# A change to a kernel

A Trainium2 kernel in raw Bass. Each change is traced through the code before it is run; then its result is given, and at the end why.

## The inputs

From the reference program:

~~~python
D_MODEL = 1024
BATCH = 1
SEQ = 512
DEPTH = 1
HEAD_DIM = 64
N_META = 16
BLOCK = 128
NEG_INF = -1e30
SWA_WINDOW = 128
SWA_Q_HEADS = 8
SWA_KV_HEADS = 2
SWA_GROUP = SWA_Q_HEADS // SWA_KV_HEADS
FOX_HEADS = 8
LRU_WIDTH = D_MODEL // 2
LRU_BLOCKS = 8
LRU_BLOCK_DIM = LRU_WIDTH // LRU_BLOCKS
CONV_WIDTH = 4
LRU_C = 8.0
REL_BUCKETS = 32
REL_MAX_DIST = 128
D_FF = ((-(-8 * D_MODEL // 3)) + 255) // 256 * 256
N_BRANCH = 3
SPLIT_SIZES = (
    SWA_Q_HEADS * HEAD_DIM,
    SWA_KV_HEADS * HEAD_DIM,
    SWA_KV_HEADS * HEAD_DIM,
    FOX_HEADS * HEAD_DIM,
    FOX_HEADS * HEAD_DIM,
    FOX_HEADS * HEAD_DIM,
    FOX_HEADS,
    LRU_WIDTH,
    LRU_WIDTH,
    N_BRANCH * D_MODEL,
)
IN_COLS = sum(SPLIT_SIZES)
M_HEADS = 4
M_HEAD_DIM = 128
M_WIDTH = M_HEADS * M_HEAD_DIM
CHUNK = 64
D_HEADS = 4
D_HEAD_DIM = 64
D_V_DIM = 2 * D_HEAD_DIM
D_WIDTH = D_HEADS * D_V_DIM
ROPE_THETA = 500000.0
ROPE_DIM = D_HEAD_DIM // 4
Q_BLOCK = 128
N_GROUPS = 4
TOP_K = 2
EPS = 1e-6
def setup_inputs(seed=0):
    out = dict(first_inputs(seed))
    for name, value in second_inputs(seed + 1).items():
        if name != "x":
            out[name + "_2"] = value
    return out
def setup_inputs(seed=0):
    import zlib
    import numpy as np
    out = dict(_drawn_inputs(seed))
    spreads = {}
    factors = {'norm_mix': 3.549,
     'swa_sinks': 64.0,
     'lru_b_r': 8.0,
     'lru_b_i': 8.0,
     'norm1_w_2': 4.739,
     'b_igate_2': 193.353,
     'conv_b_2': 52.608,
     'mlstm_norm_w_2': 18.208,
     'q_norm_w_2': 7.626,
     'k_norm_w_2': 8.0,
     'lam_q1_2': 50.616,
     'lam_k1_2': 50.544,
     'lam_q2_2': 8.0,
     'lam_k2_2': 6.194,
     'subln_w_2': 16.701,
     'b_rg_2': 20.962,
     'b_re_2': 26.088,
     'norm2_w_2': 4.766}
    for name, (base, spread) in spreads.items():
        noise = np.random.default_rng([zlib.crc32(name.encode()), seed]).standard_normal(out[name].shape)
        drawn = base * np.exp(spread * noise) if base else spread * noise
        out[name] = __import__('jax').numpy.asarray(drawn.astype(out[name].dtype))
    for name, factor in factors.items():
        out[name] = (out[name] * factor).astype(out[name].dtype)
    return out
~~~

## The kernel

This version passes the check below. Parts that the changes do not touch are left out, as marked.

~~~python
from contextlib import ExitStack
import numpy as np
import concourse.bass as bass
from concourse import mybir
F32 = mybir.dt.float32
F32R = mybir.dt.float32r
BF16 = mybir.dt.bfloat16
I32 = mybir.dt.int32
U32 = mybir.dt.uint32
ALU = mybir.AluOpType
ACT = mybir.ActivationFunctionType
AX_X = mybir.AxisListType.X
P = 128
D = 1024
KC = D // P
S = 512
# ... lines 17 to 44 left out
CW = dict(ident=P, halves=P, rope_swap=P, dist_mask=SKEW, inv_freq=1, onehot=SKEW, strict=P, expert=NE,
# ... lines 46 to 52 left out
def constants():
    c = np.zeros((P, CTOT), np.float32)
    r = np.arange(P)
    c[:, CO["ident"]:CO["ident"] + P] = np.eye(P)
# ... lines 57 to 80 left out
    at, col = 0, {}
    for rows, start in ((ROWS_A, 0), (ROWS_B, P)):
        at = start
# ... lines 84 to 91 left out
    def __call__(self, ins, k=1):
# ... lines 93 to 97 left out
def plan_dense():
    slabs, groups, bank_of, uses = [], {}, {}, [0] * 8
    turn = [0]
    def slab(name, kind, outs, banks=4):
        n = len(slabs)
        gs = []
        for o in outs:
            if kind == "W" and name[0] == "ffo":
# ... lines 106 to 113 left out
        slabs.append(dict(name=name, kind=kind, outs=gs, n=n))
    def feat(name, c0, n, meta):
        return [(name, c, h) if meta else (name, c) for c in range(c0, c0 + n) for h in range(2 if meta else 1)]
# ... lines 117 to 152 left out
    for i in range(FC // 2):
        slab(("ffo", i), "W", feat("ffo", 0, 8, False) if i == FC // 2 - 1 else [])
# ... lines 155 to 205 left out
def softmax_units(kind, tiles):
    units = []
    for pair in range(4):
        for i in range(NB):
# ... lines 210 to 214 left out
            for lo, hi in zip(cuts, cuts[1:]):
                for side in range(2):
# ... lines 217 to 219 left out
                    if kind == "fox":
                        values = [(0, tiles["vm"][h // 4][:, DH * (h % 4):DH * (h % 4) + DH])]
                        values += [(M + P * j, tiles["v"][:, j, DH * h:DH * h + DH]) for j in range(i + 1)]
                        bias = tiles["bias"][:, h, 0:own]
                    else:
                        if i == 0:
                            values = [(0, tiles["vm"][:, vcol]), (M, tiles["v"][:, 0, vcol])]
                        else:
                            values = [(0, tiles["v"][:, i - 1, vcol]), (P, tiles["v"][:, i, vcol])]
                        bias = tiles["bias"][:, h, BAND - (own - first):BAND]
                    keys = tiles["k"][half, pair, first:own] if kind == "fox" else tiles["k"][half, first:own]
                    units.append(dict(kind=kind, pair=pair, side=side, i=i, h=h, q=tiles["q"][half, pair, P * i:P * i + P],
                                      k=keys[:, lo:hi], L=hi - lo,
                                      mask=(own - P - lo) if kind == "fox" and hi == own - first else None,
                                      bias=bias[:, lo:hi], start=lo == 0, end=hi == own - first,
                                      values=[(o - lo, v) for o, v in values if lo <= o < hi]))
    return units
def shared_events():
    mean = dict(ms=1, root=1, rms=1)
# ... lines 239 to 245 stand in the diff
                   ("m2", dict(oh=2, ol=2, merged=KC, hi=KC, lo=KC))]),
    ]
    out = {}
    for family, stages in families:
        before = {}
        for tag, events in stages:
            for event, n in events.items():
                out[f"{tag}_{event}"] = (f"{family}_{event}", before.get(event, 0))
                before[event] = before.get(event, 0) + n
    for chain, events in CHAINS.items():
        n = 0
        for event, count in events:
            out[event] = (chain, n)
            n += count
    return out
CHAINS = dict(
    act_steps=[("rms1", NB + 1), ("umh_ready", 1), ("identb_ready", 1), ("lam_exp", 1), ("forget_ln", 1),
               ("lru_tanh", 4), ("lru_sqrt", 4), ("f_hi", FC), ("lam_exps", 1),
               ("if_ln", 1), ("if_g4", 1), ("if_ready", 1), ("sincos", 2), ("ml_absden", 4), ("df_out", 4),
               ("xtm_copied", 8), ("h2t_copied", 4), ("choice_exp", 1), ("g2_even", 1)],
    dve_steps=[("cols", 1), ("um_ready", 1), ("uml_ready", 1), ("ul_ready", KC),
               ("lam_abs", 1), ("lru_cols", 1), ("cols_b", 1), ("stage_ready", 8), ("conv_ready", 4), ("cum_ready", 2), ("lru_psum_read", 4), ("lru_scanned", 4), ("lru_done", 4),
               ("ada_summed", 24), ("mod_ready", 1), ("lam_prod", 2), ("h_final", 8), ("if_cum", 1),
               ("if_guard", 1), ("if_negm", 1), ("angles", 1), ("router_scaled", 1), ("ml_h", 4), ("ml_gated", 4), ("qk_roped", 8), ("df_normed", 4),
               ("group_gap", 1), ("choice_gap", 1), ("choices", 1), ("spots_ready", 1),
               ("overflow_ready", 1), ("tokens_ready", 1), ("choice_weights", 1), ("g2_odd", 1)],
# ... lines 272 to 279 left out
def build_program(nc, a, out):
    ctx = ExitStack()
    with ctx:
        sems, shared = {}, dict(SHARED)
        def S_(name):
            name = shared.get(name, (name, 0))[0]
            if name not in sems:
                sems[name] = ctx.enter_context(nc.semaphore(name))
            return sems[name]
        def when(name, value):
            return S_(name), shared.get(name, (name, 0))[1] + value
        base = (nc.sbuf_base + 63) // 64 * 64
        KB = 1024
        def at(name, kb, shape, dt=F32):
            return nc.alloc_sbuf_tensor_at(name, [P] + list(shape), dt, offset=int(base + kb * KB))[:]
        cst = at("cst", 0, [CTOT])
        ones = at("ones", 5.5, [P])
        small = at("small", 6.0, [256])
# ... lines 298 to 305 left out
        hT = at("hT", 8.5, [KC, S])
# ... lines 307 to 316 left out
        W0 = 99
# ... lines 318 to 337 left out
        fl4 = at("fl4", Z0 + 24.75, [4, T])
        bd = at("bd", Z0 + 33, [2, C1, P])
        cbias = at("cbias", Z0, [8, T])
        Sb = at("Sb", Z0 + 16.5, [4, 400])
        PT = at("PT", Z0 + 22.75, [2, 4 * P])
        merged = at("merged", Z0 + 26.75, [KC, S])
        OH = at("OH", Z0 + 43.1875, [C1, S], F32R)
        g1a = at("g1a", Z0 + 51.1875, [2, S])
        vt = at("vt", Z0 + 51.1875, [T])
        g1b = at("g1b", W0 + 24, [2, S])
        g2a = at("g2a", W0 + 28, [2, S])
        g2b = at("g2b", W0 + 36.8125, [4, S])
        FH = at("FH", W0, [FC, S], F32R)
        FL_ = at("FLo", W0 + 44, [FC, S], F32R)
        ftmp = at("ftmp", W0 + 88, [2, S])
        araw = at("araw", W0 + 92, [ARAW, SLAB])
        AHu = at("AHu", W0 + 47.5, [KC, S], F32R)
        ALu = at("ALu", W0 + 63.5, [KC, S], F32R)
        nout1 = at("nout1", W0 + 8, [2, S])
# ... lines 357 to 363 stand in the diff
        vm = at("vm", W0 + 40, [NB, W1])
        vd = at("vd", W0 + 48, [NB, W1])
        cos = at("cos", W0 + 56, [S])
        sin = at("sin", W0 + 58, [S])
        ifr = at("ifr", W0 + 60, [7, S])
        mM = at("mM", W0 + 74, [2, S])
        mG = at("mG", W0 + 103, [2, S])
        mMd = at("mMd", W0 + 78, [2, S])
        mE = at("mE", W0 + 82, [2, S])
        mS = at("mS", W0 + 86, [2, S])
        den = at("den", W0 + 90, [2, S])
        hsqm = at("hsqm", W0 + 94, [C1, S])
        posi = at("posi", W0 + 74, [S], I32)
        ang = at("ang", W0 + 76, [4, S])
        qsq = at("qsq", W0 + 74, [4, S])
        rt = at("rt", W0 + 86, [2, S])
        dP = at("dP", W0 + 60, [2, 2, S])
        dPT = at("dPT", W0 + 68, [2, S])
        hsqd = at("hsqd", W0 + 74, [C1, S])
# ... lines 383 to 407 left out
        both = at("both", T0 + 4.75, [NB, NE])
# ... lines 409 to 416 left out
        r4 = at("r4", R0 + 9.75, [32, NB])
        r8 = at("r8", R0 + 10.25, [16, 2, NB])
        later = at("later", R0 + 10.75, [NE])
        gd = at("gd", R0 + 10.875, [NB, NG])
        ge = at("ge", R0 + 10.9375, [NB, NG])
        gc = at("gc", R0 + 11, [NB, NG])
        gh = at("gh", R0 + 11.0625, [NB, NG])
        eover = at("eover", R0 + 11.125, [NOV + 1], I32)
        tok = at("tok", R0 + 11.25, [NPAIR], U32)
        wtab = at("wtab", R0 + 11.375, [NPAIR])
        tokover = at("tokover", 111.625, [2], U32)
        notin = at("notin", 111.65625, [2])
        thr = at("thr", R0 + 11.5, [2, 7])
        places = at("places", R0 + 11.5625, [2, NE])
        gaps = at("gaps", 111.375, [NPAIR])
        spot = at("spot", 111.5, [NPAIR])
        psum = ctx.enter_context(nc.psum_tensor("psum", [P, 8 * 512], F32))[:]
        def bank(b, n=512, at_=0):
            return psum[:, 512 * b + at_:512 * b + at_ + n]
# ... lines 436 to 442 stand in the diff
        wr = K("dist_mask", KC * (NG + NE)).rearrange("p (k n) -> p k n", k=KC)
        ada_acc = [K("dist_mask", 256), K("onehot", 256)]
        vfm = [K("dist_mask", 256), K("onehot", 256)]
        def col(name, c=0, n=1):
            return pcol[:, COL[name] + c:COL[name] + c + n]
        h2_dram = nc.dram_tensor("h2_rows", (S, D), F32, kind="Internal").ap()
        gs_dram = nc.dram_tensor("gain_shift", (2, D), F32, kind="Internal").ap()
        cum_dram = nc.dram_tensor("forget_sums", (8 * T,), F32, kind="Internal").ap()
        max_dram = nc.dram_tensor("running_max", (4, 2 * S), F32, kind="Internal").ap()
        skew = nc.dram_tensor("skew", (P * 8 * SKEW,), F32, kind="Internal").ap()
        def slab_dmas(s, dst):
            name = s["name"]
            k, i = name[0], name[1]
            def kview(w, n, nk=KC):
                return dst[:, 0:nk * n].rearrange("p (k n) -> p k n", k=nk), w.rearrange("(k p) n -> p k n", p=P)
            def cols(w, c0, n):
                return [kview(w[:, c0:c0 + n], n)]
            w1, w2 = a["w_in"][0], a["w_in_2"][0]
            if k == "qa":
# ... lines 462 to 478 left out
            if k == "ffo":
# ... lines 480 to 526 left out
        def freed(eng, g):
            b, used = BANK[g]
            eng.wait_ge(*when(f"bank_free{b}", used + 1))
        def merged_at(eng, tag, it):
            if it < KC:
                freed(eng, (("branch" if tag == "m1" else "branch2", 0), it))
# ... lines 533 to 537 left out
        fox = softmax_units("fox", dict(q=QO[:, 1], k=kf, v=vf, vm=vfm, bias=cbias))
        parts = fox + softmax_units("swa", dict(q=QO[:, 0], k=ka, v=va, vm=vam, bias=sbias))
        N_FOX, N_PARTS = len(fox), len(parts)
        steps = []
        for n in range(0, N_PARTS, 2):
            u = parts[n]
            t = n + 2 if u["end"] else n + 3
            steps.append(dict(n=n, qk=n, t=t, pv=t + 1, last=u["end"] and u["i"] == NB - 1, **u))
# ... lines 546 to 633 left out
        def _(sp):
            sp.dma_start(ident, a["const"][:, CO["ident"]:CO["ident"] + P]).then_inc(S_("ident_landed"), 16)
# ... lines 636 to 693 left out
        def _(pool):
# ... lines 695 to 718 left out
            for n in range(KC):
                freed(pool, ("ffo", n))
            pool.dma_start(posi, a["positions_2"][0].partition_broadcast(P)).then_inc(S_("pos_landed"), 16)
            pool.wait_ge(*when("ada_used", 24))
            for w, c0, n in ((a["w_rg_2"], 0, NG), (a["w_re_2"], NG, NE)):
                pool.dma_start(wr[:, :, c0:c0 + n], w[0].rearrange("(k p) n -> p k n", p=P)).then_inc(S_("router_landed"), 16)
# ... lines 725 to 785 left out
        def _(act):
            chain = Count(S_("act_chain"))
            def link(ins):
                chain(ins)
                act.wait_ge(chain.sem, chain.n)
            fed = [0]
            def feed(h):
                while fed[0] <= min(h, last_h):
# ... lines 794 to 799 left out
                    nc.scalar.activation(WH[:, fed[0] % HL, 0:w], raw[:, fed[0] % RAW, 0:w], ACT.Copy
# ... lines 801 to 810 left out
            def token_root(t):
                act.wait_ge(*when(f"x_landed{t}", 16))
                link(nc.scalar.activation(xs[:, t, :], xin[:, t, :], ACT.Square, accum_out=stat[:, t:t + 1]))
# ... lines 814 to 817 left out
            link(nc.scalar.activation(xms[0:M, :], xm[0:M, :], ACT.Square, accum_out=stat[0:M, 4:5]))
# ... lines 819 to 824 left out
            nc.scalar.activation(AHt[:, :, 0:M], utmp[:, 0, 0:KC * M].rearrange("p (k n) -> p k n", k=KC), ACT.Copy
                                 ).then_inc(S_("umh_ready"), 1)
            for c in range(KC):
                act.wait_ge(*when("us_ready", c + 1))
                nc.scalar.activation(AHm[:, c, :], bank(4 + c % 4), ACT.Copy, scale=col("norm_mix", c)).then_inc(S_("uh_ready"), 1)
            act.wait_ge(*when("ident_landed", 16))
            nc.scalar.activation(identb, ident, ACT.Copy).then_inc(S_("identb_ready"), 1)
# ... lines 832 to 834 left out
            def copy_out(g, dst, src, scale=1.0, func=ACT.Copy):
# ... lines 836 to 846 left out
            def mix_piece(at_):
# ... lines 848 to 853 left out
                if at_ in t_at:
# ... lines 855 to 861 left out
                    nc.scalar.activation(PT[:, :, 0:n], psum[:, 512 * 5:512 * 7].rearrange("p (m n) -> p m n", m=2)[:, :, 0:n], ACT.Copy
# ... lines 863 to 866 left out
                        act.wait_ge(*when("mix_scored", n + 1))
                        for m in (n,) if parts[n]["start"] else (n - 2, n):
                            p = Sb[:, m % 4, 0:parts[m]["L"]]
                            nc.scalar.activation(p, p, ACT.Exp, scale=-1.0, bias=peak, accum_out=stat[:, 20 + m % 4:21 + m % 4]
                                                 ).then_inc(S_("mix_exp"), 1)
                        if parts[n]["kind"] == "swa":
                            h = parts[n]["h"]
                            nc.scalar.activation(stat[:, 24 + n % 4:25 + n % 4], sinkb[:, h:h + 1], ACT.Exp, bias=peak
                                                 ).then_inc(S_("swa_sink"), 1)
                if at_ in pv_at and steps[pv_at[at_]]["last"]:
                    w = steps[pv_at[at_]]
                    act.wait_ge(*when("mix_pv", pv_at[at_] + 1))
                    if w is steps[-1]:
                        nc.scalar.activation(OH[:, C1 - 1, :], bank(7), ACT.Copy).then_inc(S_("m1_oh"), 1)
                        return
                    nc.scalar.activation(QO[:, 1 if w["kind"] == "fox" else 0, w["pair"], :], bank(7), ACT.Copy
                                         ).then_inc(S_("mix_out"), 1)
            def final_squares(n0, n1):
                for n in range(n0, n1):
# ... lines 886 to 894 stand in the diff
            def norm_split(tag, shift):
                o = 52 if tag == "n_one" else 44
                root(tag, stat[:, o:o + 4], stat[:, o - 4:o])
                for n in range(KC):
                    act.wait_ge(*when(tag + "_normed", n + 1))
                    if shift is None:
                        ins = nc.scalar.activation(AH[:, n, :], nout[:, n % 2, :], ACT.Copy)
                    else:
                        ins = nc.scalar.activation(AH[:, n, :], nout[:, n % 2, :], ACT.Identity, bias=shift[:, n:n + 1])
                    ins.then_inc(S_(tag + "_hi"), 1)
            def first_ffn():
                h = SLAB_OF[("ffg", 0)]["h"]
                feed(h + 1)
                root("n_ffn", stat[:, 44:48], stat[:, 40:44])
                act.wait_ge(*when("n_ffn_bc", 1))
                nc.scalar.activation(rT, bank(5), ACT.Copy).then_inc(S_("r_copied"), 1)
                def normed(n0, n1):
                    for n in range(n0, n1):
                        act.wait_ge(*when("n_ffn_normed", n + 1))
                        nc.scalar.activation(AH[:, n, :], nout1[:, n % 2, :], ACT.Copy).then_inc(S_("n_ffn_hi"), 1)
                def gate(c):
                    freed(act, ("ffg", c))
# ... lines 917 to 924 left out
            def split_outputs(b, src, needs, chunks=C1):
                for sem_name, value in needs:
                    act.wait_ge(*when(sem_name, value))
                for c in range(chunks):
                    nc.scalar.activation(OH[:, c, :], src[:, c, :], ACT.Copy).then_inc(S_("m1_oh"), 1)
            def split_outputs2(b, src, needs):
                for sem_name, value in needs:
                    act.wait_ge(*when(sem_name, value))
                nc.scalar.activation(OH2, src, ACT.Copy).then_inc(S_("m2_oh"), 1)
            def split_merged(tag, src, last_gate, n0):
                act.wait_ge(*when("dense_ready", GROUPS[SLAB_OF[last_gate]["outs"][-1]] + 1))
                for n in range(n0, n0 + 4):
                    merged_at(act, tag, (2 if tag == "m1" else 1) * KC + n)
                    nc.scalar.activation(AH[:, n, :], src(n), ACT.Copy, scale=0.5).then_inc(S_(tag + "_hi"), 1)
# ... lines 939 to 947 left out
            def gates_sums():
                act.wait_ge(*when("if_g", 1))
                link(nc.scalar.activation(ifr[0:4, 4, :], bank(6)[0:4], ACT.Copy))
                nc.scalar.activation(ifr[0:4, 2, :], bank(7)[0:4], ACT.Copy).then_inc(S_("if_g4"), 1)
            def gates_guard():
# ... lines 953 to 955 left out
                nc.scalar.activation(small[:, 80:96], bank(5, 16), ACT.Copy).then_inc(S_("if_ready"), 1)
# ... lines 957 to 971 left out
            def head_square(tag, c, src, dst, ready_name):
                act.wait_ge(*when(ready_name, c + 1))
                nc.scalar.activation(dst[:, c, :], src[:, c, :], ACT.Square).then_inc(S_(tag + "_squared"), 1)
            def qk_square(c):
                g = ("qd", c) if c < C1 else ("kd", c - C1)
                freed(act, g)
# ... lines 978 to 981 left out
                nc.scalar.activation(qsq[:, c % 4, :], qkd[:, c // C1, c % C1, :], ACT.Square).then_inc(S_("qk_squared"), 1)
# ... lines 983 to 992 left out
            def diff_pt_copy(n):
# ... lines 994 to 997 left out
                nc.scalar.activation(dPT[:, n % 2, 0:L], bank(6, L), ACT.Copy).then_inc(S_("df_pt_copied"), 1)
            def diff_out(h):
                act.wait_ge(*when("df_pv", 4 * h + 4))
                nc.scalar.activation(qkd[:, 0, h, :], bank(7), ACT.Copy).then_inc(S_("df_out"), 1)
# ... lines 1002 to 1021 left out
                if 0 <= n < 4 * NB:
                    diff_exp(n)
                if n >= 6 and (n - 6) % NB == 0 and (n - 6) // NB < C1:
                    diff_out((n - 6) // NB)
                if n >= 7 and (n - 7) % NB == 0 and (n - 7) // NB < C1:
                    head_square("dn", (n - 7) // NB, qkd[:, 0], hsqd, "df_out")
                if at_ == DN_SUMS:
                    root("dn", small[:, 120:136], stat[:, 0:16])
                if at_ == DN_SPREAD + 2:
                    done = SLAB_OF[("branch2", 0, 1)]["outs"][-1]
                    split_outputs2(1, qkd[:, 0], [("df_normed", C1), ("dense_ready", GROUPS[done] + 1), ("m2_ol", 1)])
            def begin(s, split=True):
                name = s["name"]
                k = name[0]
                if name in (("branch", 2, 1), ("wo", 0)):
                    split_merged("m1", lambda n: merged[:, n, :], ("gate", 2, 1, 1), 4 if k == "wo" else 0)
                if name in (("branch2", 1, 1), ("wo2", 0)):
                    split_merged("m2", merged2, ("gate2", 1, 1, 1), 4 if k == "wo2" else 0)
                if name == ("wo2", 0):
# ... lines 1041 to 1047 stand in the diff
                    for c in range(C1):
# ... lines 1049 to 1057 stand in the diff
                    nc.scalar.activation(small[:, 70:72], bank(6, 2), ACT.Exp).then_inc(S_("lam_exps"), 1)
                if name == ("gate", 0, 0, 0):
                    split_outputs(0, QO[:, 2], [("lru_done", C1)])
            def evacuate(s, gs):
                k = s["name"][0]
                for g in gs:
                    if k in ("vf", "vm", "vd", "branch", "branch2", "wo", "wo2", "ffo", "ffu", "qm", "km") or g[0] == "va":
                        continue
                    if k == "gate":
                        b, c = g[0][1], g[1]
                        src = ready(g)
                        if b == 1 and c >= 2:
                            act.wait_ge(*when("mix_qk", N_FOX))
                        if b == 1 and c >= 4:
                            merged_at(act, "m1", KC + c - 4)
                        if b == 2:
                            act.wait_ge(*when("mix_pv", N_FOX // 2))
                        if b == 2 and c >= 6:
                            merged_at(act, "m1", KC + c - 2)
# ... lines 1077 to 1099 left out
                    elif k == "fl":
# ... lines 1101 to 1104 left out
                        if g[2] == 1:
                            freed(act, ("fl", 0, 0))
                            freed(act, ("fl", 0, 1))
# ... lines 1108 to 1122 left out
            def rows_copy(c):
                act.wait_ge(*when("x_major", c + 1))
                nc.scalar.activation(xtm[:, :, P * c:P * c + P], bank(6 + c % 2).rearrange("p (t n) -> p t n", t=NB), ACT.Copy
                                     ).then_inc(S_("xtm_copied"), 1)
            def end(s):
# ... lines 1128 to 1131 left out
                if k == "ffu":
                    for c in (2 * name[1], 2 * name[1] + 1):
                        freed(act, ("ffu", c))
                        nc.scalar.activation(FH[:, c, :], ftmp[:, c % 2, :], ACT.Copy).then_inc(S_("f_hi"), 1)
                if k in ("wo", "wo2"):
                    tag = "n_ffn" if k == "wo" else "n_two"
                    for c in (2 * name[1], 2 * name[1] + 1):
                        freed(act, (k, c))
                        if k == "wo":
                            nc.scalar.activation(AHu[:, c, :], hT[:, c, :], ACT.Copy, scale=col("norm_ffn", c)).then_inc(S_("u_hi"), 1)
# ... lines 1142 to 1144 left out
                        nc.scalar.activation(sq, hT[:, c, :], ACT.Square).then_inc(S_(tag + "_squared"), 1)
                        if k == "wo2" and c >= 2:
                            rows_copy(c - 2)
                if k in ("qm", "km"):
                    for c in range(2):
                        freed(act, (k, 2 * name[1] + c))
# ... lines 1151 to 1196 left out
            def h2_copy(t):
                nc.scalar.activation(h2t[t], xtm[:, t, :], ACT.Copy, scale=stat[:, 48 + t:49 + t]
# ... lines 1199 to 1208 left out
            nc.scalar.activation(g2row[:, 0:512], bank(2), ACT.Copy).then_inc(S_("g2_even"), 1)
# ... lines 1210 to 1217 left out
            def act_copy(t):
# ... lines 1219 to 1221 left out
                nc.scalar.activation(AT[:, t % 2, :], bank(2, 2 * P), ACT.Copy).then_inc(S_("at_ready"), 1)
# ... lines 1223 to 1238 left out
        def _(dve):
            V = nc.vector
            chain = Count(S_("dve_chain"))
            def link(ins):
                chain(ins)
                dve.wait_ge(chain.sem, chain.n)
# ... lines 1245 to 1257 left out
            def tokens_turned(t):
                for half in range(2):
                    u = 2 * t + half
                    dve.wait_ge(*when("xt_ready", u + 1))
                    V.tensor_copy(hT[:, 4 * half:4 * half + 4, P * t:P * t + P], bank(u % 2).rearrange("p (k n) -> p k n", k=4)
# ... lines 1263 to 1339 left out
            def lru_out(c):
                freed(dve, ("yc", c))
# ... lines 1342 to 1346 left out
            def first_ffn():
# ... lines 1348 to 1351 left out
                inverse("n_ffn", stat[:, 44:48])
# ... lines 1353 to 1359 left out
                def normed(n0, n1):
                    for n in range(n0, n1):
                        if n >= 2:
                            dve.wait_ge(*when("n_ffn_lo", n - 1))
                        V.scalar_tensor_tensor(nout1[:, n % 2, :], hT[:, n, :], col("norm_ffn", n), rT, ALU.mult, ALU.mult
# ... lines 1365 to 1379 left out
            def two_norms():
                r1, ms2, r2, r12, wg = stat[:, 44:48], stat[:, 48:52], stat[:, 52:56], stat[:, 56:60], small[:, 200:208]
                w = col("norm_final", 0, 8)
                link(V.tensor_tensor(wg, w, gain, ALU.mult))
                dve.wait_ge(*when("n_fin_turned", 1))
                V.tensor_scalar(stat[:, 40:44], bank(4, 8)[:, 0:8:2], 1.0 / D, EPS, ALU.mult, ALU.add).then_inc(S_("n_fin_ms"), 1)
                inverse("n_fin", r1)
                dve.wait_ge(*when("n_fin_rms", 1))
                link(V.tensor_tensor(ms2, bank(4, 8)[:, 1:8:2], r1, ALU.mult))
                link(V.tensor_tensor(ms2, ms2, r1, ALU.mult))
                V.tensor_scalar(ms2, ms2, 1.0 / D, EPS, ALU.mult, ALU.add).then_inc(S_("n_one_ms"), 1)
                dve.wait_ge(*when("n_one_root", 1))
                link(V.reciprocal(r2, r2))
                V.tensor_tensor(r12, r2, r1, ALU.mult).then_inc(S_("n_one_rms"), 1)
                dve.wait_ge(*when("n_one_bc", 1))
                for n in range(KC):
                    if n >= 2:
                        dve.wait_ge(*when("n_one_lo", n - 1))
                    V.scalar_tensor_tensor(nout[:, n % 2, :], hT[:, n, :], wg[:, n:n + 1], bank(7), ALU.mult, ALU.mult
                                           ).then_inc(S_("n_one_normed"), 1)
# ... lines 1400 to 1405 stand in the diff
            def norm_lo(tag, n, shift):
                dve.wait_ge(*when(tag + "_hi", n + 1))
                hi = AH[:, n, :].bitcast(F32)
                if shift is None:
                    ins = V.tensor_tensor(AL[:, n, :], nout[:, n % 2, :], hi, ALU.subtract)
                else:
                    ins = V.scalar_tensor_tensor(AL[:, n, :], nout[:, n % 2, :], shift[:, n:n + 1], hi, ALU.add, ALU.subtract)
                ins.then_inc(S_(tag + "_lo"), 1)
            def gates_rows():
                dve.wait_ge(*when("if_ln", 1))
                f8 = slice(0, 8)
                link(V.tensor_scalar(ifr[f8, 2, :], ifr[f8, 0, :], 0.0, None, ALU.min))
                link(V.tensor_tensor(ifr[f8, 1, :], ifr[f8, 1, :], ifr[f8, 2, :], ALU.subtract))
                link(V.memset(ifr[f8, 2, :], 1.0))
                V.tensor_tensor_scan(ifr[f8, 3, :], ifr[f8, 2, :], ifr[f8, 1, :], 0.0, ALU.mult, ALU.add
                                     ).then_inc(S_("if_cum"), 1)
            def gates_maximum():
                dve.wait_ge(*when("if_g4", 1))
                link(V.tensor_tensor_scan(ifr[0:4, 5, :], ifr[0:4, 4, :], ifr[0:4, 4, :], 0.0, ALU.max, ALU.max))
# ... lines 1425 to 1630 left out
            summed = []
# ... lines 1632 to 1634 left out
                for a_ in range(8):
                    link(V.tensor_scalar(spread[:, a_, a_:], K("expert")[:, 0:8 - a_], 8.0, float(a_), ALU.mult, ALU.add))
                    if a_:
                        link(V.tensor_scalar(spread[:, a_, 0:a_], K("expert")[:, 8 - a_:8], 8.0, float(a_), ALU.mult, ALU.add))
                link(V.tensor_scalar(iota[:, CAP:], iota[:, 0:CAP], float(CAP), None, ALU.add))
                link(V.tensor_scalar(thr[:, 0, :], K("expert")[:, 1:8], float(CAP), 0.5, ALU.mult, ALU.add))
                link(V.tensor_scalar(thr[:, 1, :], thr[:, 0, :], -1.0, None, ALU.add))
                link(V.tensor_scalar(places[:, 0, :], K("expert"), NE // 2 - 0.5, float(CAP), ALU.is_ge, ALU.mult))
                link(V.scalar_tensor_tensor(places[:, 1, :], places[:, 0, :], -0.5 * NE / CAP, K("expert"), ALU.mult, ALU.add))
                odd = places[:, 0, :].rearrange("p (e j) -> p j e", j=2)[:, 1]
                link(V.tensor_scalar(odd, odd, -1.0, float(CAP), ALU.mult, ALU.add))
                link(V.scalar_tensor_tensor(places[:, 1, :], places[:, 1, :], OVER - 0.5, places[:, 1, :], ALU.is_ge, ALU.add))
            def router_scale():
                dve.wait_ge(*when("router_shift", 1))
                link(V.tensor_tensor(rb, bank(6, NG + NE), rb, ALU.add))
                dve.wait_ge(*when("router_landed", 32))
                V.tensor_tensor(wr, wr, gain.unsqueeze(2).to_broadcast([P, KC, NG + NE]), ALU.mult).then_inc(S_("router_scaled"), 1)
            def modulation():
                dve.wait_ge(*when("ada_used", 24))
# ... lines 1654 to 1661 stand in the diff
            nlam = small[:, 97:98]
            def split_outputs(b, chunks=C1):
                m = MIXERS[b]
                for c in range(chunks):
                    dve.wait_ge(*when("m1_oh", C1 * b + c + 1))
                    V.tensor_tensor(OLs[m][:, c, :], QO[:, m, c, :], OH[:, c, :].bitcast(F32), ALU.subtract
                                    ).then_inc(S_("m1_ol"), 1)
            def begin(s, split=True):
                name = s["name"]
                k = name[0]
                after = SLABS[s["n"] + 1:s["n"] + 2]
                if after and after[0]["kind"] == "A":
                    if s["n"] > 1 and SLABS[s["n"] - 2]["kind"] == "A":
                        feed(s["h"] + 1)
                    summed.append(after[0]["a"])
                    ada_sums(after[0])
                if name in (("branch", 2, 1), ("wo", 0)):
                    for n in range(4 if k == "wo" else 0, KC if k == "wo" else 4):
                        dve.wait_ge(*when("m1_hi", n + 1))
# ... lines 1681 to 1689 left out
                if split:
                    feed(s["h"] + 1)
                if name == ("ffo", 0):
# ... lines 1693 to 1704 left out
            def evacuate(s, gs):
                k = s["name"][0]
                for g in gs:
                    if k == "branch":
# ... lines 1709 to 1711 left out
                        freed(dve, (("gate", b), c))
                        ins = V.scalar_tensor_tensor(tile, tile, 1.0, src, ALU.add, ALU.mult)
                        ins.then_inc(S_(f"bank_free{BANK[g][0]}"), 1)
                        if b:
                            freed(dve, g)
                            merged_at(dve, "m1", KC * (b - 1) + c)
                            V.tensor_tensor(merged[:, c, :], merged[:, c, :], tile, ALU.add).then_inc(S_("m1_merged"), 1)
                    elif k == "branch2":
# ... lines 1720 to 1722 left out
                        freed(dve, (("gate2", b), c))
                        dst = tile if b else merged2(c)
                        V.scalar_tensor_tensor(dst, tile, 1.0, src, ALU.add, ALU.mult).then_inc(S_(f"bank_free{BANK[g][0]}"), 1)
                        if b:
                            freed(dve, g)
                            merged_at(dve, "m2", c)
                            V.tensor_tensor(merged2(c), merged2(c), tile, ALU.add).then_inc(S_("m2_merged"), 1)
                    elif k in ("wo", "wo2", "ffo"):
# ... lines 1731 to 1734 left out
                        if k == "wo2":
                            ins = V.scalar_tensor_tensor(hT[:, n, :], src, gate1[:, n:n + 1], hT[:, n, :], ALU.mult, ALU.add)
                        else:
                            ins = V.tensor_tensor(hT[:, n, :], src, hT[:, n, :], ALU.add)
# ... lines 1739 to 1774 left out
            def end(s):
# ... lines 1776 to 1799 left out
                if k == "wo":
                    for c in (2 * name[1], 2 * name[1] + 1):
                        dve.wait_ge(*when("u_hi", c + 1))
                        V.scalar_tensor_tensor(ALu[:, c, :], hT[:, c, :], col("norm_ffn", c), AHu[:, c, :].bitcast(F32),
# ... lines 1804 to 1824 left out
            for s in SLABS:
                if s["kind"] == "A":
                    if s["a"] not in summed:
# ... lines 1828 to 2016 left out
        def _(pe):
# ... lines 2018 to 2027 left out
            def pieces(s):
# ... lines 2029 to 2046 left out
                split = {("xc", 0): "ul_ready", ("ffg", 0): "u_lo", ("ffg", 1): "n_ffn_lo", ("if", 0): "n_one_lo", ("wo", 0): "m1_lo", ("wo2", 0): "m2_lo"}.get(name)
                for j, g in enumerate(s["outs"]):
                    dst = take(g)
                    meta = g[-1] == "meta"
                    if g[0] == "va":
                        if not meta:
                            freed(pe, ("vt", 0, 0))
                            freed(pe, ("vt", 0, 1))
                            for t in range(NB):
                                ins = nc.tensor.transpose(bank(BANK[g][0], P, P * t), vt[:, M + P * t:M + P * t + P], ident)
                        else:
                            ins = nc.tensor.transpose(dst[0:M, 0:P], vt[:, 0:M], ident)
# ... lines 2059 to 2061 left out
                    for c in range(nk):
                        first, last = c == 0, c == nk - 1
                        if split and j == 0:
                            pe.wait_ge(*when(split, c + 1))
# ... lines 2066 to 2088 left out
            def head_spread(tag, b):
                pe.wait_ge(*when(tag + "_rms", 1))
                for c in range(C1):
                    for t in range(NB):
                        ins = MM(bank(b + c, P, P * t), rms16[:, NB * c + t:NB * c + t + 1].to_broadcast([P, P]), ident,
                                 start=True, stop=True)
                    ins.then_inc(S_(tag + "_bc"), 1)
            def norm_sums():
                pe.wait_ge(*when("n_ffn_added", KC - 2))
                for t in range(NB):
                    ins = MM(bank(4, 1, t), merged[:, 0, P * t:P * t + P], ones[:, 0:1], start=t == 0, stop=False, skip_group_check=True)
                ins.then_inc(S_("n_ffn_summed"), 1)
                pe.wait_ge(*when("n_ffn_squared", KC))
                for t in range(NB):
                    ins = MM(bank(4, 1, t), merged[:, KC - 1, P * t:P * t + P], ones[:, 0:1], start=False, stop=True,
                             skip_group_check=True)
                ins.then_inc(S_("n_ffn_summed"), 1)
            def norm_spread():
                pe.wait_ge(*when("n_ffn_rms", 1))
                for t in range(NB):
                    ins = MM(bank(5, P, P * t), stat[:, 44 + t:45 + t].to_broadcast([P, P]), ident, start=True, stop=True)
# ... lines 2110 to 2115 left out
            def rows_of(c):
                freed(pe, ("wo2", c))
                if c == KC - 1:
                    pe.wait_ge(*when("n_two_added", KC - 2))
                    for t in range(NB):
                        MM(bank(4, 1, t), square_at(0)[:, P * t:P * t + P], ones[:, 0:1], start=t == 0, stop=False, skip_group_check=True)
                    pe.wait_ge(*when("n_two_squared", KC))
                    for t in range(NB):
                        ins = MM(bank(4, 1, t), square_at(c)[:, P * t:P * t + P], ones[:, 0:1], start=False, stop=True,
                                 skip_group_check=True)
                    ins.then_inc(S_("n_two_summed"), 1)
                for t in range(NB):
                    ins = MM(bank(5, NG + NE, (NG + NE) * t), hT[:, c, P * t:P * t + P], wr[:, c, :], start=c == t == 0,
                             stop=c == KC - 1, skip_group_check=True)
# ... lines 2130 to 2133 left out
                for t in range(NB):
                    ins = nc.tensor.transpose(bank(6 + c % 2, P, P * t), hT[:, c, P * t:P * t + P], ident)
# ... lines 2136 to 2141 left out
            def gates_rows():
# ... lines 2143 to 2145 left out
                MM(bank(6)[0:4], ident[f8, 0:4], ifr[f8, 0, :], start=True, stop=False)
                MM(bank(6)[0:4], ident[f8, 4:8], ifr[f8, 3, :], start=False, stop=True)
                MM(bank(7)[0:4], ident[f8, 4:8], ifr[f8, 3, :], start=True, stop=True).then_inc(S_("if_g"), 1)
            def gates_columns():
                pe.wait_ge(*when("if_g4", 1))
                for j in range(NB):
                    ins = nc.tensor.transpose(bank(5, 4, 4 * j), ifr[0:4, 4, P * j:P * j + P], ident[0:4, 0:4])
# ... lines 2153 to 2180 left out
            def qk_spread(c):
# ... lines 2182 to 2185 left out
                for t in range(NB):
                    for j in range(2):
                        r1 = rms64[:, 2 * (NB * c + t) + j:2 * (NB * c + t) + j + 1].to_broadcast([P, DH])
                        ins = MM(bank(2 + c % 2, P, P * t)[DH * j:DH * j + DH], r1, ident, start=True, stop=True)
# ... lines 2190 to 2211 left out
            def diff_transposes(m):
# ... lines 2213 to 2215 left out
                for j in range(m % NB + 1):
                    ins = nc.tensor.transpose(bank(6, P, P * j), dP[:, m % 2, 0, P * j:P * j + P], ident)
# ... lines 2218 to 2260 left out
            def mix_piece(at_):
# ... lines 2262 to 2291 left out
                if at_ in t_at:
# ... lines 2293 to 2297 left out
                    for m in (n, n + 1):
                        for j, (lo, v) in enumerate(parts[m]["values"]):
                            ins = nc.tensor.transpose(bank(5 + m % 2, P, P * j), Sb[:, m % 4, lo:lo + P], ident)
                    ins.then_inc(S_("mix_pt"), 1)
            def ranks():
                pe.wait_ge(*when("choices", 1))
                pe.wait_ge(*when("xtm_copied", KC))
                MM(bank(7, NB * NE), K("strict"), both.rearrange("p t n -> p (t n)"), start=True, stop=False, skip_group_check=True)
                for b in range(1, NB + 1):
                    n = NE * (NB + 1 - b)
                    ins = MM(bank(7, n, NE * b), ones, both.rearrange("p t n -> p (t n)")[:, 0:n], start=False, stop=b == NB,
                             skip_group_check=True)
# ... lines 2310 to 2312 left out
            def tokens_turned(t):
                for half in range(2):
# ... lines 2315 to 2318 left out
                    for j in range(4):
                        c = 4 * half + j
                        ins = nc.tensor.transpose(bank(u % 2, P, P * j), xin[:, t, P * c:P * c + P], ident)
# ... lines 2322 to 2325 left out
            nc.tensor.transpose(bank(7, na), rowsA[0:na], ident[0:na, 0:na]).then_inc(S_("col_mm"), 1)
            pe.wait_ge(*when("xs_ready", 2))
            for c in range(KC):
                ins = nc.tensor.transpose(bank(2, M, M * c), xms[0:M, P * c:P * c + P], ident[0:M, 0:M])
# ... lines 2330 to 2334 left out
            for c in range(KC):
                if c >= 4:
                    pe.wait_ge(*when("ul_ready", c - 3))
                for t in range(NB):
                    ins = nc.tensor.transpose(bank(4 + c % 4, P, P * t), xs[:, t, P * c:P * c + P], ident)
# ... lines 2340 to 2347 left out
            def ffn_out(s):
# ... lines 2349 to 2351 left out
                wl = WL[:, s["h"] % RAW, :].rearrange("p (k n) -> p k n", k=2)
                for c in range(KC):
                    if i == 0 and c < 4:
                        pe.wait_ge(*when(f"bank_free{c}", BANK[("ffo", c)][1]))
                    if i == 0 and c == 6:
                        pe.wait_ge(*when("mod_ready", 1))
                    for j in range(2):
                        kk = 2 * i + j
                        if c == 0:
                            pe.wait_ge(*when("f_lo", kk + 1))
                        ins = split3(bank(c), wh[:, j, P * c:P * c + P], wl[:, j, P * c:P * c + P], FH[:, kk, :], FL_[:, kk, :],
                                     kk == 0, kk == FC - 1)
                    if i == FC // 2 - 1:
                        ins.then_inc(S_("dense_ready"), 1)
                if i < FC // 2 - 1:
                    ins.then_inc(S_("ffo_used"), 1)
            def begin(s):
                name = s["name"]
                k = name[0]
# ... lines 2371 to 2387 stand in the diff
                        ins.then_inc(S_(tag + "_bc"), 1)
                    pe.wait_ge(*when("lam_prod", 2))
                    for j in range(2):
                        MM(bank(6, 1, j), small[0:DH, 68 + j:69 + j].to_broadcast([DH, P]), ones[0:DH, 0:1],
                           start=True, stop=True).then_inc(S_("lam_sums"), 1)
                if k == "branch2":
                    pe.wait_ge(*when("m2_ol", name[1] + 1))
            def end(s):
                name = s["name"]
                k = name[0]
                if name == ("qm", 0):
                    gates_rows()
                if name == ("km", 0):
                    pe.wait_ge(*when("gain_two", 1))
                    for n, x in enumerate((gain, shift2)):
                        ins = nc.tensor.transpose(bank(7, P, P * n)[0:KC], x, ident)
                    ins.then_inc(S_("gs_turned"), 1)
                    router_shift()
                if name == ("qm", 1):
                    pe.wait_ge(*when("h_final", KC))
                    gates_columns()
                if name == ("xc", 0):
# ... lines 2410 to 2412 left out
                    nc.tensor.transpose(bank(5, nb), rowsB[0:nb], ident[0:nb, 0:nb]).then_inc(S_("col_b_mm"), 1)
# ... lines 2414 to 2430 left out
            for s in SLABS:
# ... lines 2432 to 2465 left out
                elif s["name"][0] == "ffo":
# ... lines 2467 to 2489 left out
            for c in range(KC):
                ins = MM(bank(2 + c // 4, P, P * (c % 4)), gate2[:, c:c + 1].to_broadcast([P, P]), ident, start=True, stop=True)
# ... lines 2492 to 2507 left out
            def transpose_rows(t):
# ... lines 2509 to 2512 left out
                for j in range(KC):
                    ins = nc.tensor.transpose(bank(j // 4, P, P * (j % 4)), Xg[:, t % 2, j::KC], ident)
                ins.then_inc(S_("tx_done"), 1)
            def transpose_act(t):
# ... lines 2517 to 2519 left out
                for j in range(2):
                    ins = nc.tensor.transpose(bank(2, P, P * j), sA[:, t % 2, j::2], ident)
# ... lines 2522 to 2574 left out
~~~

## The check

Each version is built for the chip and then run in the instruction-level simulator with its race detector on. The run must end, and the outputs must be finite and agree with the reference within bounds. A version can fail by a data race, a semaphore race, a deadlock, NaN or inf, wrong values, a read of memory that it has not written, or a refusal by the build. The simulator fills memory that was never written with NaN and refuses most reads of bytes that still belong to an earlier tile. The race detector takes semaphore waits and drains, with what follows from them, as order. Queue order serves between TensorE's matmuls and transposes, except in the row-tile case below; on another engine it does not order a compute instruction's write after an earlier compute instruction's read, whatever the distance. It also counts as data races, when nothing orders them, two engines on one PSUM bank and 32-partition quadrant, reads included; two matmuls from different row tiles of one tiling mode into one bank and quadrant; and two Pool instructions in which different Q7 cores both read or both write the same 16 partitions, the cores being counted from each operand's start partition. A wait on an engine's compute instruction covers its earlier compute instructions. Most reads of SBUF or PSUM bytes last written under another tensor's name are refused, padding included.

## Change 1, to the kernel above

~~~diff
--- before.py
+++ after.py
@@ -239,7 +239,7 @@
     norm = dict(squared=KC, summed=KC, bc=1, **mean)
     split = dict(normed=KC, hi=KC, lo=KC)
     families = [
-        ("norm", [("n_ffn", dict(norm, **dict(split, summed=2))), ("n_fin", norm), ("n_one", dict(bc=1, **mean, **split)),
+        ("norm", [("n_ffn", dict(norm, **dict(split, summed=2))), ("n_fin", dict(squared=KC, summed=KC, **mean)), ("n_one", dict(bc=1, **mean, **split)),
                   ("mn", dict(squared=C1, summed=C1, bc=C1, **mean)),
                   ("dn", dict(squared=C1, summed=C1, bc=C1, **mean)), ("n_two", dict(squared=KC, summed=1, **mean))]),
         ("merge", [("m1", dict(oh=3 * C1, ol=3 * C1, merged=2 * KC, hi=KC, lo=KC)),
@@ -357,7 +357,8 @@
         rT = at("rT", W0 + 12, [S])
         nrst = at("nrst", W0 + 68, [S])
         nout = at("nout", W0 + 70, [2, S])
-        nsq = at("nsq", W0 + 92, [4, S])
+        nsq = at("nsq", W0 + 92, [KC, S])
+        wsq = at("wsq", W0 + 88, [KC, 32])
         qkm = at("qkm", W0, [2, C1, S])
         om = at("om", W0 + 16, [C1, S])
         qkd = at("qkd", W0 + 24, [2, C1, S])
@@ -436,7 +437,7 @@
         def K(name, w=None):
             return cst[:, CO[name]:CO[name] + (w or CW[name])]
         ident = K("ident")
-        wsq = small[:, 208:224].rearrange("p (n j) -> p n j", j=2)
+        sel4 = small[:, 208:210]
         here = K("onehot", 2 * NB * NPAIR).rearrange("p (n j) -> p n j", j=NPAIR)
         rest3 = K("onehot", 256 + 2 * 2 * NB)[:, 256:].rearrange("p (c n) -> p c n", c=2)
         ids = K("ids").rearrange("p (n j) -> p n j", j=2)
@@ -886,9 +887,7 @@
                     freed(act, ("ffo", n))
                     if n == 0:
                         act.wait_ge(*when("mod_ready", 1))
-                    if n >= 4:
-                        act.wait_ge(*when("n_fin_summed", n - 3))
-                    nc.scalar.activation(nsq[:, n % 4, :], hT[:, n, :], ACT.Square).then_inc(S_("n_fin_squared"), 1)
+                    nc.scalar.activation(nsq[:, n, :], hT[:, n, :], ACT.Square).then_inc(S_("n_fin_squared"), 1)
             def root(tag, dst, src):
                 act.wait_ge(*when(tag + "_ms", 1))
                 nc.scalar.activation(dst, src, ACT.Sqrt).then_inc(S_(tag + "_root"), 1)
@@ -1041,7 +1040,7 @@
                     nc.scalar.activation(small[:, 244:245], eps, ACT.Sqrt).then_inc(S_("act_chain"), 1)
                     chain.n += 1
                 if name == ("if", 0):
-                    final_squares(0, 4)
+                    final_squares(0, KC - 1)
                 if split:
                     feed(s["h"] + 1)
                 if name == ("qf", 1):
@@ -1049,9 +1048,9 @@
                         act.wait_ge(*when("lru_ratio", c + 1))
                         nc.scalar.activation(xc[:, c, :], xc[:, c, :], ACT.Sqrt).then_inc(S_("lru_sqrt"), 1)
                 if name == ("if", 0):
-                    final_squares(4, KC)
+                    final_squares(KC - 1, KC)
                     act.wait_ge(*when("n_fin_summed", KC))
-                    nc.scalar.activation(nrst[0:2, :], bank(4)[0:2], ACT.Copy).then_inc(S_("n_fin_rows"), 1)
+                    nc.scalar.activation(nrst, bank(4), ACT.Copy).then_inc(S_("n_fin_rows"), 1)
                     root("n_fin", stat[:, 44:48], stat[:, 40:44])
                     norm_split("n_one", shift1)
                     act.wait_ge(*when("lam_sums", 2))
@@ -1400,6 +1399,7 @@
                     if n:
                         norm_lo("n_one", n - 1, shift1)
                 norm_lo("n_one", KC - 1, shift1)
+                dve.wait_ge(*when("n_fin_bc", 1))
                 for n in range(KC):
                     V.scalar_tensor_tensor(hT[:, n, :], hT[:, n, :], w[:, n:n + 1], bank(5), ALU.mult, ALU.mult
                                            ).then_inc(S_("h_final"), 1)
@@ -1654,8 +1654,12 @@
                 V.tensor_tensor(mod, bank(6, 48), col("b_ada_2", 0, 48), ALU.add).then_inc(S_("mod_ready"), 1)
                 dve.wait_ge(*when("mod_ready", 1))
                 link(V.scalar_tensor_tensor(gain, scale1, 1.0, col("norm1_w_2", 0, 8), ALU.add, ALU.mult))
+                link(V.memset(wsq, 0.0))
                 link(V.tensor_tensor(wsq[:, :, 1], col("norm_final", 0, 8), col("norm_final", 0, 8), ALU.mult))
                 link(V.memset(wsq[:, :, 0], 1.0))
+                link(V.tensor_tensor(sel4, ident[:, 0:2], ident[:, 32:34], ALU.add))
+                link(V.tensor_tensor(sel4, sel4, ident[:, 64:66], ALU.add))
+                link(V.tensor_tensor(sel4, sel4, ident[:, 96:98], ALU.add))
                 V.tensor_tensor(small[0:DH, 68:70], small[0:DH, 64:68:2], small[0:DH, 65:68:2], ALU.mult).then_inc(S_("lam_prod"), 1)
                 V.tensor_scalar(small[:, 112:116], col("subln_w_2").to_broadcast([P, 4]), 0.8, None, ALU.mult
                                 ).then_inc(S_("lam_prod"), 1)
@@ -2371,17 +2375,19 @@
                 if name == ("ffo", 0):
                     columns_of_pending()
                 if name == ("if", 0):
+                    freed(pe, ("ffo", 4))
+                    for n in range(KC):
+                        pe.wait_ge(*when("n_fin_squared", n + 1))
+                        g = 32 * (n % 4)
+                        MM(bank(4)[g:g + 32], wsq[:, n, :], nsq[:, n, :], start=n < 4, stop=n >= 4, skip_group_check=True
+                           ).then_inc(S_("n_fin_summed"), 1)
                     for b in range(8):
                         pe.wait_ge(*when(f"bank_free{b}", BANK[("ffo", b)][1] + 1))
-                    for n in range(KC):
-                        pe.wait_ge(*when("n_fin_squared", n + 1))
-                        MM(bank(4)[0:2], wsq[:, n, :], nsq[:, n % 4, :], start=n == 0, stop=n == KC - 1
-                           ).then_inc(S_("n_fin_summed"), 1)
                     pe.wait_ge(*when("n_fin_rows", 1))
                     for t in range(NB):
-                        ins = nc.tensor.transpose(bank(4, 2, 2 * t), nrst[0:2, P * t:P * t + P], ident[0:2, 0:2])
+                        ins = MM(bank(4, 2, 2 * t), nrst[:, P * t:P * t + P], sel4, start=True, stop=True)
                     ins.then_inc(S_("n_fin_turned"), 1)
-                    for tag, b, c0 in (("n_fin", 5, 44), ("n_one", 7, 56)):
+                    for tag, b, c0 in (("n_one", 7, 56), ("n_fin", 5, 44)):
                         pe.wait_ge(*when(tag + "_rms", 1))
                         for t in range(NB):
                             ins = MM(bank(b, P, P * t), stat[:, c0 + t:c0 + t + 1].to_broadcast([P, P]), ident, start=True, stop=True)
~~~

### Trace

1. Hunks in order.
- `families`: `n_fin` loses its `bc` entry.
- Tiles: `nsq` grows from [4,S] to [KC,S] at W0+92, and `wsq` becomes its own tile [KC,32] at W0+88.
- `small[:, 208:224]` loses the name `wsq`; `small[:, 208:210]` becomes `sel4`.
- ACT `final_squares`: slot `n` instead of `n % 4`, and the `n_fin_summed` wait is gone.
- ACT `begin(("if",0))`: squares 0..6 run before `feed`, 7 after.
- ACT copy into `nrst`: all 128 partitions.
- DVE `two_norms`: adds a wait on `n_fin_bc`.
- DVE `modulation`: memset of `wsq`, and three adds that build `sel4`.
- PE `("if",0)`: sums go to four 32-partition strips of bank 4 before the wait on all banks; the turn becomes four matmuls with `sel4`; the two spreads swap places.

2. Semaphore names. `shared_events` gives each listed event an offset. Offsets for `norm_bc` were n_ffn 0, n_fin 1, n_one 2, mn 3. They are now n_ffn 0, n_one 1, mn 2. `n_fin_bc` is no longer in the map, so `S_` makes a semaphore of its own with offset 0. PE raises `norm_bc` from 1 to 2 at n_one, then `n_fin_bc` from 0 to 1. DVE waits `norm_bc >= 2`, and later `n_fin_bc >= 1`. Both have one incrementing engine, so neither wait can be met by a foreign increment. The ms, root, rms, squared and summed offsets do not move.

3. Does the swapped spread make a cycle? PE now waits `n_one_rms` (`norm_rms >= 3`) before it spreads anything. DVE reaches that increment through `n_fin_turned`, `n_fin_root` inside `inverse`, `n_fin_rms` (its own) and `n_one_root`. ACT supplies the roots, the second in `norm_split`. None of these waits on `n_fin_bc`. The n_fin spread's wait, `norm_rms >= 2`, is then already true. r1 in `stat[:, 44:48]` still stands, since r2 and r12 go to 52:56 and 56:60. There is no cycle.

4. Is bank 5 read too early? The h_final loop reads `bank(5)`, which is now written after bank 7. `dve.wait_ge(*when("n_fin_bc", 1))` stands before that loop, and the increment sits on the last matmul of that spread. It is ordered.

5. Space and overlaps. `nsq` is 8*2 = 16 KiB, W0+92 to W0+108, that is 191 to 207 KiB above base. The printed `mG` already ends at W0+107 = 206 KiB. The exact base and `ARAW*SLAB` are left out. Raw slabs of 8*256 fp32 are 8 KiB, so an `araw` of two would already end at the same 207 KiB. Against 208 KiB usable this leaves 1024 bytes for the base; the base value is not printed. `wsq` takes 8*32*4 = 1024 bytes, W0+88 to W0+89. `FL_` is 22*2 = 44 KiB, ending exactly at W0+88, so it does not touch `wsq`. `ftmp` covers W0+88 to W0+92 and does overlap it.

6. Can the memset of `wsq` meet live `ftmp`? `ftmp` is used in the ffu slabs: ACT copies it to `FH` (`f_hi`), and DVE forms the low part. Modulation waits `ada_used` 24, and PE calls `columns_of_pending()` at `("ffo", 0)`, so the last column sums can arrive there. The call of `modulation()` is left out; DVE has a `("ffo", 0)` branch with hidden lines. The ordering of begin, evacuate and end can be inferred: ACT in `begin(("if",0))` waits for ffo to be freed before its `feed`, so a slab is evacuated before the next one begins. At `("ffo",0)` the low parts are then already issued. DVE's wait on its own `mod_ready`, then the link on `gain`, cover the earlier DVE reads, and the low-part work depends on ACT's `f_hi`. After that `ftmp` has no user in the printed code.

7. Does PE read `wsq` before DVE wrote it? The ACT wait on `mod_ready` does not cover it, because the memset comes after that increment. PE has `freed(pe, ("ffo", 4))`, raised by DVE's evacuation of ffo group 4. That follows modulation in DVE's order: PE cannot finish bank 6 of ffo without `mod_ready`, and the wsq writes are linked straight afterwards. A wait on a DVE instruction covers its earlier ones, so wsq and sel4 are complete. All 32 columns are written under the name `wsq`: memset, then column 1, then column 0, each linked.

8. The strip matmuls. n=0: g=0, start. n=3: g=96, start. n=4: g=0, no start, stop. n=7: g=96, stop. wsq[:, n, :] is [128,32], nsq [128,512], output [32,512] fp32, one bank. The skill page on PSUM says the clear covers the bank only in the quadrants written, so the start at g=32 does not clear g=0's bits, and n=4 adds onto n=0. Column tiles may share a bank, and all strips use the full row range, so no different row tiles meet. The TensorE page permits output starts 0/32/64/96. Bank 4's old contents were read by DVE before `bank_free4`. The other banks are not written here.

9. Slots of `nsq`. Each n has its own slot, so dropping the summed wait exposes no reuse. First trip: ACT waits ffo 0 freed and `mod_ready`, which covers DVE's sums over `araw`. Slots 4..7 at W0+100 to W0+108 need the same cover and have it. hT[:, 7] is read after ffo 7 is freed. PE waits `n_fin_squared` n+1 before each use.

10. Deadlock through `feed`? ACT now needs ffo 0..6 evacuated before it splits the next slab. If DVE split that slab between evacuations 3 and 4, this would lock. The DVE loop is left out. The branch code in `begin(("wo",0))` on both engines presumes that the preceding evacuation is complete, and `ffo`'s last slab lists all eight groups together. DVE's evacuation needs only PE's finished banks, so the order closes as far as printed. Square 7 comes after feed and needs no PE sum.

11. `nrst` and the turn. Bank 4 is fully written on 128 partitions: rows g and g+1 carry sums, the other thirty zeros. ACT waits `n_fin_summed` 8 and copies all of it. The old `FL_` bytes there were last read by PE's ffo matmuls, which that wait also covers. `sel4` has ones at rows j, 32+j, 64+j, 96+j in column j. MM with lhsT nrst [128,128] and rhs sel4 [128,2] gives [token, j] with the four partials summed, in columns 2t and 2t+1. DVE reads 0:8:2 and 1:8:2, matching. PE overwrites bank 4 only after `n_fin_rows`. Each small group starts and stops alone.

12. `sel4` operands: DVE reads of `ident` in SBUF, both inputs on quadrant 0, linked one by one. The ident DMA is behind PE transposes whose results DVE has long awaited. `small[:, 208:210]` shows no other user in the printed lines.

13. Weighing. No printed line gives a race or a wrong sum. The riskiest new access is PE's read of `wsq` in former `ftmp` bytes, closed by `freed(pe, ("ffo", 4))`. What remains is the unseen place of `modulation()`, the DVE evacuation order, and bytes past W0+100. The forecast is a pass.

Verdict before the run: it passes the check (chance of passing: 79 in 100).

### Result

The version passed the check. It also gave the right result on a Trainium2 chip.

## Why change 1 passed

A near version failed with a data race:

~~~text
PsumBankConflict: PSUM bank conflict (core 0): DVE READ(psum) and the earlier PE WRITE(psum) both use PSUM bank 5, partitions 0-31, and nothing orders them: the earlier instruction is PE instruction #4335 and engine DVE is only synchronized with PE instructions through #4331.
Prior Instruction I-11136 :  PE Matmult out=[dt.float32@psum_set+2944:[[4096, 128], [1, 128]]] in=[dt.float32@cst_49_set:[[1329, 128], [1, 128]], dt.float32@stat_59_set+47:[[64, 128], [0, 128]]] start_tensor_calc=True stop_tensor_calc=True tile_size=(128, 128) tile_position=(0, 0)  update:S[n_fin_bc]++1
[cut]
~~~

From that version to this one:

~~~diff
--- before.py
+++ after.py
@@ -1041,5 +1041,5 @@
                     chain.n += 1
                 if name == ("if", 0):
-                    final_squares(0, 4)
+                    final_squares(0, KC - 1)
                 if split:
                     feed(s["h"] + 1)
@@ -1049,5 +1049,5 @@
                         nc.scalar.activation(xc[:, c, :], xc[:, c, :], ACT.Sqrt).then_inc(S_("lru_sqrt"), 1)
                 if name == ("if", 0):
-                    final_squares(4, KC)
+                    final_squares(KC - 1, KC)
                     act.wait_ge(*when("n_fin_summed", KC))
                     nc.scalar.activation(nrst, bank(4), ACT.Copy).then_inc(S_("n_fin_rows"), 1)
@@ -1400,4 +1400,5 @@
                         norm_lo("n_one", n - 1, shift1)
                 norm_lo("n_one", KC - 1, shift1)
+                dve.wait_ge(*when("n_fin_bc", 1))
                 for n in range(KC):
                     V.scalar_tensor_tensor(hT[:, n, :], hT[:, n, :], w[:, n:n + 1], bank(5), ALU.mult, ALU.mult
~~~

The easiest place to break is DVE's `h_final` loop, which reads `bank(5)`. Before the change, PE spread `("n_fin", 5, 44)` and then `("n_one", 7, 56)`. DVE's wait on `n_one_bc` for bank 7 therefore also covered the earlier bank 5 matmuls, because a wait on an engine's compute instruction covers its earlier compute instructions. The change swaps the tuples, so that wait no longer reaches bank 5, and it moves `n_fin_bc` onto its own semaphore. The added `dve.wait_ge(*when("n_fin_bc", 1))` restores the order.

The near version lacks this line. Its message names a PE matmul into element 2944, which is 5*512 + 384, the t=3 block of bank 5, fed by `stat` column 47 and incrementing `n_fin_bc`. DVE was synchronized only through #4331, four matmuls before #4335; that is likely the last `n_one` spread.

The rule, from the check and the PSUM skill page, is that PE and DVE may not use one bank and quadrant unordered.

The strip sums hold as well. The first matmul of each 32-partition strip starts it, the PSUM page limits the clear to the bank and quadrants written, and `sel4` adds the four partials. The near version's other difference is how the squares are split around `feed`; its message blames nothing there.

The trace in hindsight. The forecast was right. Step 4 decided it: it asked whether bank 5 is read early and closed on the very line the near version lacks. Step 3 rightly found no cycle in the swapped spreads, and step 8 the strip accumulation. Step 6 rested on the unseen call of `modulation()`, step 10 on the left-out DVE loop, and step 5 on the unprinted base and a supposed `araw` size. The pass settles that the build found room, that `ftmp` is free before the memset of `wsq`, and that squaring seven groups before `feed` does not lock.

To carry over. When two producer groups on one engine swap order, check every consumer that waited only on the formerly later group's semaphore. It may have been covering the other group's PSUM bank, which then needs another wait that covers it before the read.
